# Transformer layer with adaptive modulation, two attention branches and a gated FFN

A Trainium2 kernel in Tile, and a series of changes to it. Each change is traced through the code, then its result is given.

Weight slices arrive by DMA in `raw` tiles, are split into float32r high and low parts in `hi` and `lo` tiles, and meet activations split the same way in three TensorE products per block, accumulated in `pm` PSUM tiles. When a group of slices is finished, ScalarE and VectorE evacuate it. Side work such as attention heads, transposes and row sums is written as Python generators on the threads `qa`, `qb`, `qc` and `qn`, which run first in, first out and are forced forward by `drain` calls. The order in which the code issues instructions gives each engine its program. Semaphores derived from tile accesses order the engines against each other, and a tag's slot is reused once the earlier tile's readers are done.

## The inputs

The reference program's inputs, by name, type and shape:

~~~text
x: float32 [1, 256, 2048]
c: float32 [1, 2048]
positions: int32 [1, 256]
norm1_gain: float32 [1, 2048]
norm2_gain: float32 [1, 2048]
w_ada: float32 [1, 2048, 12288]
b_ada: float32 [1, 12288]
w_in: float32 [1, 2048, 16984]
gla_gate_up: float32 [1, 16, 1024]
gla_gate_bias: float32 [1, 1024]
gla_norm_gain: float32 [1, 2048]
w_branch_gla: float32 [1, 2048, 2048]
w_branch_dsa: float32 [1, 2048, 2048]
w_merge_out: float32 [1, 2048, 2048]
w_ffn_gate_up: float32 [1, 2048, 11264]
w_ffn_down: float32 [1, 5632, 2048]
final_norm_gain: float32 [2048]
~~~

## The kernel

This version passes the check below. Parts that the changes do not touch are left out, as marked.

~~~python
from collections import deque
from contextlib import ExitStack
import concourse.bass as bass
import concourse.tile as tile
from concourse import mybir
F32 = mybir.dt.float32
F32R = mybir.dt.float32r
I32 = mybir.dt.int32
AF = mybir.ActivationFunctionType
ALU = mybir.AluOpType
AX = mybir.AxisListType
PSUM = bass.MemoryType.PSUM
D = 2048
S = 256
KT = D // 128
DFF = 5632
EPS = 1e-6
C_Q, C_V, C_R, C_LR = 0, 2048, 4096, 6144
C_DQ, C_DK, C_DV, C_IDX, C_GA, C_GB = 6160, 8208, 10256, 12304, 12888, 14936
SMALL = (16, 8, 4, 2, 1)
RAW_BUFS = 3
EARLY_RAWS = 3
HL_BUFS = 4
AHEAD = 2
INIT_KTS = (4, 4, 4, 4)
ADA_DONE = 8
ADA_LEAD = (0, 2, 4)
MID = 2
NORM_STEPS = "p 01 11 p p 20 21 30 31"
NORM_DONE = "0000 1233 3333 4557 7777 7777"
SLOT = 3.6
ORDER = "d0 a0 a1 d1 a2 a3 d2 y0 y1 d3 y2 y3"
FF_PARTS = ((0, 4), (4, 4), (8, 3))
NEG = -1.0e30
FILL = -3.0e38
TAKEN = -3.4e38
TWO_PI_PARTS = (6.0, 0.25, 0.03125, 0.001953125, -1.7817820413768004e-05)
PI = 3.141592653589793
class Mm:
    def __init__(self, w, k0, nk, c0, nc, grp, first, last):
        self.w, self.k0, self.nk, self.c0, self.nc = w, k0, nk, c0, nc
        self.grp, self.first, self.last = grp, first, last
        self.by_token = self.defer = False
        self.home = ()
        self.ahead = AHEAD
class Grp:
    def __init__(self, act, evac, need=None, late=False, cost=0.6):
        self.act, self.evac, self.need, self.late, self.cost, self.ps = act, evac, need, late, cost, None
        self.mid = None
class Lr:
    pass
class Ada:
    def __init__(self, c0, nc, nseg, j0, nj, acc, pre=None):
        self.c0, self.nc, self.nseg, self.j0, self.nj, self.acc, self.pre = c0, nc, nseg, j0, nj, acc, pre
        self.by_seg = False
class Call:
    def __init__(self, fn):
        self.fn = fn
class Thread:
    def __init__(self):
        self.q, self.cur = deque(), None
    def add(self, gen):
        self.q.append(gen)
    def step(self):
        while True:
            if self.cur is None:
                if not self.q:
                    return None
                self.cur = self.q.popleft()
            try:
                return next(self.cur) or 0.0
            except StopIteration:
                self.cur = None
    def drain(self, until=lambda: False):
        while not until():
            if self.step() is None:
                return
def tile_layer(tc, x, c, positions, norm1_gain, norm2_gain, w_ada, b_ada, w_in, gate_up, gate_bias,
               gla_gain, w_gla, w_dsa, w_merge, w_ffn_up, w_ffn_down, final_gain, cst, out):
    nc = tc.nc
    pe, act, dve, pool, sp = nc.tensor, nc.scalar, nc.vector, nc.gpsimd, nc.sync
    with (
        tc.tile_pool(name="const", bufs=1) as cp,
        tc.tile_pool(name="stream", bufs=1) as stp,
        tc.tile_pool(name="big", bufs=1) as bp,
        tc.tile_pool(name="psum", bufs=1, space=PSUM) as pp,
        ExitStack() as late_pools,
        tc.manual_schedule(),
    ):
        early = ExitStack()
        wp = early.enter_context(tc.tile_pool(name="early", bufs=1))
        serial = [0]
        def name(s):
            serial[0] += 1
            return f"{s}_{serial[0]}"
        def psum_main():
            return pp.tile([128, 512], F32, tag="pm", bufs=4, name=name("pm"))
        def psum_aux():
            return pp.tile([128, 512], F32, tag="pa", bufs=3, name=name("pa"))
        def psum_held():
            return pp.tile([128, 512], F32, tag="ph", bufs=1, name=name("ph"))
        def g8(tag, dt=F32, shape=(128, D)):
            return bp.tile(list(shape), dt, tag=tag, bufs=1 if tag in ("gC", "gD") else 2, name=name(tag))
        def parts8(tag):
            return g8(tag, F32R, (128, 8, S))
        def hpair():
            return bp.tile([128, KT, 2, S], F32R, tag="h", bufs=1, name=name("h"))
        def work(tag, bufs, shape, dt=F32):
            return wp.tile(list(shape), dt, tag=tag, bufs=bufs, name=name(tag))
        def t4(tag):
            return work(tag, 4 if tag == "mm" else 1, [128, 2, 512])
        def t2(tag):
            return work(tag, 2, [128, 384])
        cc = cp.tile([128, 528], F32, name="cc")
        act.dma_start(cc, cst)
        ident, mask, invf = cc[:, 0:128], cc[:, 128:512], cc[:, 512:528]
        maskv = mask.rearrange("p (l t i) -> p l t i", l=6, t=2)
        craw = cp.tile([128, 16], F32, name="craw")
        sp.dma_start(craw, c.rearrange("(p j) -> p j", j=16))
        xs = [g8("gB") for _ in range(2)]
        for t in range(2):
            sp.dma_start(xs[t], x[t * 128:(t + 1) * 128, :])
        rows = work("rows", 1, [128, 2, 128])
        rows0, rows1 = rows[:, 0], rows[:, 1]
        act.dma_start(rows0[0:96, :], b_ada.rearrange("(r q) -> r q", q=128))
        act.dma_start(rows0[96:112, :], norm1_gain.rearrange("(r q) -> r q", q=128))
        act.dma_start(rows1[0:16, :], norm2_gain.rearrange("(r q) -> r q", q=128))
        act.dma_start(rows1[16:32, :], gla_gain.rearrange("(r q) -> r q", q=128))
        act.dma_start(rows1[32:40, :], gate_bias.rearrange("(r q) -> r q", q=128))
        posi = cp.tile([128, 2], I32, name="posi")
        act.dma_start(posi, positions.rearrange("(t p) -> p t", p=128), allow_slow_non_contiguous=True)
        ones = cp.tile([128, 128], F32, name="ones")
        pool.memset(ones, 1.0)
        half = cp.tile([128, 2], F32, name="half")
        pool.memset(half, -0.5)
        sc = cp.tile([128, 16], F32, name="sc")
        act.activation(sc, craw, AF.Silu)
        cols = cp.tile([128, 152], F32, name="cols")
        pcol = psum_aux()
        pe.transpose(pcol[:, 0:112], rows0[0:112, :], ident[0:112, 0:112])
        pe.transpose(pcol[:, 112:152], rows1[0:40, :], ident[0:40, 0:40])
        dve.tensor_copy(cols, pcol[:, 0:152])
        b_sh1, b_sc1, b_sh2, b_sc2 = (cols[:, i * 16:i * 16 + 16] for i in (0, 1, 3, 4))
        n1c, n2c, gngc, gbc = cols[:, 96:112], cols[:, 112:128], cols[:, 128:144], cols[:, 144:152]
        mods = cp.tile([128, 4, KT], F32, name="mods")
        A1, B1, A2, B2 = (mods[:, i, :] for i in range(4))
        posf = cp.tile([128, 2], F32, name="posf")
        ang = cp.tile([128, 2, 16], F32, name="ang")
        kf = cp.tile([128, 2, 16], F32, name="kf")
        sin = cp.tile([128, 2, 16], F32, name="sin")
        cos = cp.tile([128, 2, 16], F32, name="cos")
        def rope_tables():
            pool.tensor_copy(posf, posi)
            for t in range(2):
                dve.tensor_scalar_mul(ang[:, t], invf, posf[:, t:t + 1])
# ... lines 156 to 166 left out
        def rstd_of(ss, n, k):
            pool.tensor_scalar(ss, ss, 1.0 / n, EPS, ALU.mult, ALU.add)
            pool.tensor_tensor(ss, ss, half[:, 0:k], ALU.pow)
        def mean_of_three(ss):
            pool.tensor_tensor(ss[:, :, 0], ss[:, :, 0], ss[:, :, 1], ALU.add)
            pool.tensor_tensor(ss[:, :, 0], ss[:, :, 0], ss[:, :, 2], ALU.add)
            pool.tensor_scalar(ss[:, :, 0], ss[:, :, 0], 1.0 / D, EPS, ALU.mult, ALU.add)
        def last_rstd(dst, ss, t):
            pool.tensor_scalar(dst, ss[:, t, 3:4], 1.0 / D, ss[:, t, 0:1], ALU.mult, ALU.add)
            pool.tensor_tensor(dst, dst, half[:, 0:1], ALU.pow)
        qa, qb, qc, qn = Thread(), Thread(), Thread(), Thread()
        state = {}
        h1 = hpair()
        def act_h(h):
            return lambda kt: (h[:, kt, 0, :], h[:, kt, 1, :])
        def act_g8(hi, lo):
            return lambda kt: (hi[kt // 8][:, kt % 8, :], lo[kt // 8][:, kt % 8, :])
        items = []
        def add_group(w, c0, ncol, grp, k0=0, nkt=KT, extra=None):
            for k in range(k0, k0 + nkt, 4):
                nk = min(4, k0 + nkt - k)
                items.append(Mm(w, k, nk, c0, ncol, grp, k == k0, k + nk == k0 + nkt))
                if extra:
                    extra()
        def by_token(at):
            items[at].defer = items[at + 1].by_token = True
        def load(it):
            if it.extra:
                raw = work("raw", EARLY_RAWS, [128, D])
            else:
                raw = stp.tile([128, D], F32, tag="raw", bufs=RAW_BUFS, name=name("raw"))
# ... lines 198 to 224 left out
        def pre_mm(it, rests_last=False):
            it.hl = []
            if isinstance(it, Lr):
                it.both = (stp.tile([128, 1024], F32R, tag="hi", bufs=HL_BUFS, name=name("hi"))[:, 0:KT * 32]
# ... lines 229 to 238 left out
            for k in range(0, nk, per):
# ... lines 240 to 243 left out
                else:
                    hv, lv = (stp.tile([128, 1024], F32R, tag=v, bufs=HL_BUFS, name=name(v))[:, 0:m * ncol]
# ... lines 246 to 255 left out
        def pre(its):
            gens = [(pre_ada if isinstance(it, Ada) else pre_mm)(it) for it in its]
            while gens:
                for g in gens[:]:
                    if next(g, gens) is gens:
                        gens.remove(g)
# ... lines 262 to 274 left out
            def products(it, parts, k, t):
                kt = it.k0 + k
                if g.need:
                    g.need(kt, t)
                xh, xl = g.act(kt)
                hv, lv = parts[k]
                o = g.ps[t][:, 0:it.nc]
                a, b = xh[:, t * 128:(t + 1) * 128], xl[:, t * 128:(t + 1) * 128]
                pe.matmul(o, a, hv, start=it.first and k == 0, stop=False)
                pe.matmul(o, a, lv, start=False, stop=False)
                pe.matmul(o, b, hv, start=False, stop=it.last and k == it.nk - 1)
# ... lines 286 to 304 left out
            def loads():
                nonlocal ld
                while ld < len(raws):
                    kind = raws[ld].extra
                    held = sum(it.extra == kind for it in raws[pr:ld])
                    if held >= (EARLY_RAWS if kind else RAW_BUFS):
                        return
                    load(raws[ld])
                    ld += 1
# ... lines 314 to 330 left out
            def pre_steps(**order):
                nonlocal pr, pre_mms
                yield from pre_mm(raws[pr], **order)
                pr += 1
                pre_mms += 1
                loads()
# ... lines 337 to 367 left out
        def first_norm():
            ss = cp.tile([128, 2, 4], F32, name="ss1")
            for t in range(2):
                for n in range(4):
                    junk = psum_main()
                    act.activation(junk, xs[t][:, n * 512:(n + 1) * 512], AF.Square, accum_out=ss[:, t, n:n + 1])
            s1 = cp.tile([128, 2, 2], F32, name="s1")
            pool.tensor_tensor(s1, ss[:, :, 0:2], ss[:, :, 2:4], ALU.add)
            pool.tensor_tensor(s1[:, :, 0], s1[:, :, 0], s1[:, :, 1], ALU.add)
            rstd_of(s1[:, :, 0], D, 2)
            for t in range(2):
                act.mul(xs[t], xs[t], s1[:, t, 0:1])
        def mod_columns(ps, n, A, B, bsc, bsh, gain):
            dve.tensor_tensor(B, ps[:, 0:n], bsh, ALU.add)
            dve.tensor_tensor(A, ps[:, n:2 * n], bsc, ALU.add)
            dve.scalar_tensor_tensor(A, A, 1.0, gain, ALU.add, ALU.mult)
        def modulated(kts, h, A, B, temp, on_act, between=None):
            for kt in kts:
                src = xs[kt // 8][:, (kt % 8) * S:(kt % 8 + 1) * S]
                tmp = temp()
                act.activation(h[:, kt, 0, :], src, AF.Identity, bias=B[:, kt:kt + 1], scale=A[:, kt:kt + 1])
                if on_act:
                    act.activation(tmp, src, AF.Identity, bias=B[:, kt:kt + 1], scale=A[:, kt:kt + 1])
                else:
                    dve.tensor_scalar(tmp, src, A[:, kt:kt + 1], B[:, kt:kt + 1], ALU.mult, ALU.add)
                if between:
                    between(kt)
                dve.tensor_sub(h[:, kt, 1, :], tmp, h[:, kt, 0, :].bitcast(F32))
        adac = bp.tile([128, D], F32, tag="acc", bufs=1, name="acc")
        def column_sums(blocks, dst):
            for i in range(0, len(blocks), 4):
                ps = psum_aux()
                part = blocks[i:i + 4]
                for j, b in enumerate(part):
                    pe.transpose(ps[:, j * 128:(j + 1) * 128], b, ident)
                dve.reduce_sum(dst[:, i:i + len(part)], ps[:, 0:len(part) * 128].rearrange("p (j c) -> p j c", c=128), AX.X)
        def transpose_x():
            pts = {}
            for k in range(0, KT, 2):
                pts[k] = psum_main() if k % 4 else psum_aux()
                for i in range(2):
                    for t in range(2):
                        pe.transpose(pts[k][:, i * S + t * 128:i * S + t * 128 + 128],
                                     xs[t][:, (k + i) * 128:(k + i + 1) * 128], ident)
                for w in sorted(pts):
                    if min(2 * w + 4, KT) <= k + 2:
                        act.copy(xs[w // 8][:, (w % 8) * S:(w % 8 + 2) * S], pts.pop(w))
        def init_columns(s, k0, nk):
            a2 = init_acc(s, nk)
            pc = cp.tile([128, 2 * nk], F32, name=name("pc"))
            column_sums([a2[:, seg, a * 128:(a + 1) * 128] for seg in range(2) for a in range(nk)], pc)
            kk = slice(k0, k0 + nk)
            mod_columns(pc, nk, A1[:, kk], B1[:, kk], b_sc1[:, kk], b_sh1[:, kk], n1c[:, kk])
        def init_modulate(k0, nk, on_act=True, between=None):
            modulated(range(k0, k0 + nk), h1, A1, B1, lambda: work("mod", 2, [128, S]), on_act, between)
        def first_slice():
            split = state["pre_steps"](rests_last=True)
            next(split)
            init_columns(*slices[0])
            init_modulate(*slices[0][1:], False, lambda kt: kt % 2 == 0 and next(split, None))
            next(split, None)
# ... lines 429 to 431 left out
        def init_evac(s, g):
            dst = (qk, vv, rr)[g // 4]
            o = (g % 4) * 512
            def f(ps):
                for t in range(2):
                    d = dst[t][:, o:o + 512]
                    if s == 0:
                        act.copy(d, ps[t])
                    else:
                        dve.tensor_tensor(d, d, ps[t], ALU.add)
            return f
        def init_acc(s, nk):
            w = nk * 128
            a = adac[:, (s % 2) * 1024:(s % 2) * 1024 + 2 * w] if w <= 512 else adac[:, 0:2 * w]
            return a.rearrange("p (s n) -> p s n", s=2)
        def init_ada(s, k0, nk):
            w = nk * 128
            nj = max(1, D // (2 * w))
            nj = 16 // -(-16 // nj)
            a = init_acc(s, nk)
            return [Ada(k0 * 128, w, 2, j0, nj, lambda: a) for j0 in range(0, 16, nj)]
# ... lines 453 to 457 left out
        def first_transposes():
            first_norm()
            transpose_x()
# ... lines 461 to 480 left out
        def init_end():
            nonlocal wp
            early.close()
            wp = late_pools.enter_context(tc.tile_pool(name="work", bufs=1))
            rope_tables()
            state["gup"] = t4("fC")[0:32].rearrange("p a b -> p (a b)")
            for i in range(2):
                act.dma_start(state["gup"][i * 16:(i + 1) * 16], gate_up)
            state["at"] = work("AT", 1, [128, 3, 128])
            state["dg"] = work("dg", 1, [128, 2, 32])
            pool.memset(state["at"], 0.0)
            pool.memset(state["dg"], 0.0)
        items.append(Call(init_end))
        def lr_evac(ps):
            lrT = t2("PT")
            act.copy(lrT[0:32, 0:S], ps[0:32, 0:S])
            dve.tensor_tensor(lrT[0:16, 0:S], lrT[0:16, 0:S], ps[0:16, S:2 * S], ALU.add)
            state["lrT"] = lrT
            state["lr"] = True
            qa.add(gla())
# ... lines 501 to 573 left out
            def small(pg, l, lhs, rhs):
                for kb in range(8):
                    o = pg[(kb % 4) * 32:(kb % 4) * 32 + 32, (l * 2 + kb // 4) * 32:(l * 2 + kb // 4) * 32 + 32]
                    for d in range(2):
                        cs = slice(d * S + kb * 32, d * S + kb * 32 + 32)
                        pe.matmul(o, lhs[:, cs], rhs[:, cs], start=d == 0, stop=d == 1)
# ... lines 580 to 660 left out
        def scale_o(h):
            for t in range(2):
                r = rr[t][:, h * 512:(h + 1) * 512]
                dve.tensor_scalar_mul(r, r, hs[h][:, t:t + 1])
        def rope(v, nh, dh, rot, step):
            hf = rot // 2
            vt = v.rearrange("p t (h e) -> p t h e", e=dh)
            a, b = vt[:, :, :, 0:hf], vt[:, :, :, hf:rot]
            co, si = (w[:, :, ::step].unsqueeze(2).to_broadcast([128, 2, nh, hf]) for w in (cos, sin))
            tmp = work("rp", 1, [128, 2, 128])
            u, w = (tmp[:, i, 0:2 * nh * hf].rearrange("p (t h e) -> p t h e", t=2, h=nh) for i in range(2))
            pool.tensor_tensor(u, a, si, ALU.mult)
            pool.tensor_tensor(w, b, si, ALU.mult)
            pool.tensor_tensor(a, a, co, ALU.mult)
            pool.tensor_tensor(a, a, w, ALU.subtract)
            pool.tensor_tensor(b, b, co, ALU.mult)
            pool.tensor_tensor(b, b, u, ALU.add)
        ikw = cp.tile([128, 2, 72], F32, name="ikw")
        bias = cp.tile([128, 384], F32, name="bias")
        BT = ((0, 128), (128, 384))
        def idx_evac(g):
            def f(ps):
                if g == 0:
                    state["iq"] = t4("tm")
                iq = state["iq"]
                for t in range(2):
                    if g == 0:
                        act.copy(iq[:, t, 0:292], ps[t][:, 0:292])
                    else:
                        act.copy(iq[:, t, 292:512], ps[t][:, 0:220])
                        dve.tensor_copy(ikw[:, t], ps[t][:, 220:292])
                if g == 1:
                    qb.add(idx_transposes())
# ... lines 694 to 721 left out
        def idx(iqT, ikT):
            for h in range(8):
# ... lines 724 to 728 left out
                rl = t2("S")
                act.activation(rl[:, 0:384], ps[:, 0:384], AF.Relu, scale=0.125)
                for t, (a, b) in enumerate(BT):
                    w = ikw[:, t, 64 + h:65 + h]
                    if h == 0:
                        dve.tensor_scalar_mul(bias[:, a:b], rl[:, a:b], w)
                    else:
                        dve.scalar_tensor_tensor(bias[:, a:b], rl[:, a:b], w, bias[:, a:b], ALU.mult, ALU.add)
                if h % 2:
                    yield 1.4
            wk = t2("S")
            pool.affine_select(wk[:, 0:128], bias[:, 0:128], [[-1, 128]], ALU.is_ge, FILL, base=0, channel_multiplier=1)
            pool.affine_select(wk[:, 128:384], bias[:, 128:384], [[-1, 256]], ALU.is_ge, FILL, base=128, channel_multiplier=1)
            yield 0.1
            top = work("top", 2, [128, 8])
            for r in range(8):
                for a, b in BT:
                    dve.max(top, wk[:, a:b])
                    dve.match_replace(wk[:, a:b], top, wk[:, a:b], TAKEN)
                if r % 2:
                    yield 2.6
            dve.tensor_scalar(bias, wk[:, 0:384], TAKEN, -1.0, ALU.is_equal, ALU.add)
            dve.tensor_scalar_mul(bias, bias, -NEG)
            pool.affine_select(bias[:, 0:128], bias[:, 0:128], [[-1, 128]], ALU.is_ge, NEG, base=0, channel_multiplier=1)
            pool.affine_select(bias[:, 128:384], bias[:, 128:384], [[-1, 256]], ALU.is_ge, NEG, base=128, channel_multiplier=1)
            state["bias"] = True
            yield 0.8
        for g in range(2):
            add_group(w_in, C_IDX + g * 292, 292, Grp(act_h(h1), idx_evac(g)))
        seg_items = []
        accs = {}
        def seg_start(i):
            def f():
                if i == 0:
                    qa.drain(lambda: "gla" in state)
                elif i < 3:
                    reduce_columns(i - 1)
                accs["t"] = bp.tile([128, D], F32, tag="acc", bufs=1, name=name("acc"))
            return f
        def reduce_columns(i):
            dst, b = ((A2, b_sc2), (B2, b_sh2))[i]
            column_sums([accs["t"][:, a * 128:(a + 1) * 128] for a in range(KT)], dst)
            dve.tensor_tensor(dst, dst, b, ALU.add)
            if i == 0:
                dve.scalar_tensor_tensor(A2, A2, 1.0, n2c, ALU.add, ALU.mult)
        def bcast_row(tag, row):
            t = g8(tag)
            act.dma_start(t, row.unsqueeze(0).to_broadcast([128, D]))
            return t
        def reduce_rows(dst, n):
            o = slice(n * 512, (n + 1) * 512)
            ps = psum_aux()
            pe.matmul(ps, ones, accs["t"][:, o], start=True, stop=True)
            dve.tensor_tensor(dst[:, o], dst[:, o], ps, ALU.add)
        for i, seg in enumerate((4, 3, 2, 5)):
            for j in range(16):
                seg_items.append(Ada(seg * D, D, 1, j, 1, lambda: accs["t"].unsqueeze(1), seg_start(i) if j == 0 else None))
        every = [0]
        def spread(limit):
            def f():
                every[0] += 2
                if every[0] >= 3 and len(seg_items) > limit:
                    every[0] -= 3
                    items.append(seg_items.pop(0))
            return f
        heads = {}
        done_heads = [0]
        ob = {}
        def qk_evac(which, g):
            def f(ps):
                qb.drain()
                tm = t4("tm")
                for t in range(2):
                    if which == 0:
                        act.mul(tm[:, t], ps[t], 128 ** -0.5)
                    else:
                        dve.tensor_copy(tm[:, t], ps[t])
                qb.add(qk_transposes(which, g, tm))
            return f
        def qk_transposes(which, g, tm):
            rope(tm, 4, 128, 32, 1)
            yield 0.2
            yield 0.2
            qc.drain(lambda: done_heads[0] >= g * 4)
            dst = t4("fB" if which else "fA").rearrange("p a b -> p (a b)")
            heads[g, which] = dst
            for i in range(2):
                ps = psum_aux()
                for a in range(2):
                    for t in range(2):
                        pe.transpose(ps[:, a * S + t * 128:a * S + t * 128 + 128],
                                     tm[:, t, (i * 2 + a) * 128:(i * 2 + a + 1) * 128], ident)
                (act.copy if i else dve.tensor_copy)(dst[:, i * 512:(i + 1) * 512], ps)
                yield 0.4
        def v_evac(g):
            def f(ps):
                qc.drain(lambda: done_heads[0] >= g * 4)
                qa.drain(lambda: "z" in state)
                v = t4("fC")
                for t in range(2):
                    (act.copy if t else dve.tensor_copy)(v[:, t], ps[t])
                heads[g, 2] = v
                qc.add(attend(g))
            return f
        def attend(g):
            if g > 0:
                qa.drain(lambda: "gla" in state)
            ob[g] = g8(("gD", "gC", "gr", "gr")[g], F32R, (128, 4, 2, S))
            qb.drain(lambda: (g, 1) in heads and (g, 0) in heads)
            q, k, v = (heads.pop((g, i)) for i in range(3))
            pt = st = None
            for h in range(6):
                nst = npt = None
                if h < 4:
                    ps = psum_aux()
                    for t, (a, b) in enumerate(BT):
                        o = h * S + t * 128
                        pe.matmul(ps[:, a:b], q[:, o:o + 128], k[:, h * S:h * S + b - a], start=True, stop=True)
                    nst = t2("S")
                    dve.tensor_tensor(nst[:, 0:384], ps[:, 0:384], bias, ALU.add)
                    mx = work("mx", 2, [128, 2])
                    sm = work("sm", 2, [128, 2])
                    for t, (a, b) in enumerate(BT):
                        dve.reduce_max(mx[:, t:t + 1], nst[:, a:b], AX.X, negate=True)
                    for t, (a, b) in enumerate(BT):
                        act.activation(nst[:, a:b], nst[:, a:b], AF.Exp, bias=mx[:, t:t + 1], accum_out=sm[:, t:t + 1])
                if st is not None:
                    pq = psum_aux()
                    for i in range(3):
                        pe.transpose(pq[:, i * 128:(i + 1) * 128], st[:, i * 128:(i + 1) * 128], ident)
                    npt = t2("PT")
                    act.copy(npt[:, 0:384], pq[:, 0:384])
                if h < 4:
                    yield 1.3
# ... lines 863 to 865 left out
                if pt is not None:
                    po = psum_aux()
                    hh = h - 2
                    pe.matmul(po[:, 0:S], v[:, 0, hh * 128:(hh + 1) * 128], pt[:, 0:256], start=True, stop=False)
                    pe.matmul(po[:, 128:S], v[:, 1, hh * 128:(hh + 1) * 128], pt[:, 256:384], start=False, stop=True)
                    hi, lo = ob[g][:, hh, 0, :], ob[g][:, hh, 1, :]
                    act.copy(hi, po[:, 0:S])
                    dve.tensor_sub(lo, po[:, 0:S], hi.bitcast(F32))
                    done_heads[0] += 1
                st, pt = nst, npt
                yield 1.1
        def dsa_groups(g):
            ex = spread(16) if g >= 2 else None
            for which, c0 in ((0, C_DQ), (1, C_DK)):
                add_group(w_in, c0 + g * 512, 512, Grp(act_h(h1), qk_evac(which, g)), extra=ex)
            add_group(w_in, C_DV + g * 512, 512, Grp(act_h(h1), v_evac(g)), extra=ex)
        mm = {}
        mT = {}
        def gate_a_evac(n):
            def f(ps):
                mm[n] = t4("mm")
                for t in range(2):
                    act.activation(mm[n][:, t], ps[t], AF.Sigmoid)
            return f
        def y_a_evac(n):
            def f(ps):
                for t in range(2):
                    dve.tensor_tensor(mm[n][:, t], mm[n][:, t], ps[t], ALU.mult)
            return f
        def gate_b_evac(n):
            def f(ps):
                state["sg"] = t4(("fA", "fB")[n % 2])
                for t in range(2):
                    act.activation(state["sg"][:, t], ps[t], AF.Sigmoid)
            return f
        def y_b_evac(n):
            def f(ps):
                sg = state["sg"]
                for t in range(2):
                    dve.tensor_tensor(sg[:, t], sg[:, t], ps[t], ALU.mult)
                    dve.tensor_tensor(mm[n][:, t], mm[n][:, t], sg[:, t], ALU.add)
                qb.add(m_transposes(n))
            return f
        def split_transposes(src, kt0, dst):
            for i in range(2):
                ps = psum_aux()
                for a in range(2):
                    for t in range(2):
                        pe.transpose(ps[:, a * S + t * 128:a * S + t * 128 + 128],
                                     src[:, t, (i * 2 + a) * 128:(i * 2 + a + 1) * 128], ident)
                kt = kt0 + i * 2
                hi = dst[kt // 8][:, kt % 8:kt % 8 + 2, :].rearrange("p a t -> p (a t)")
                lo = dst[2 + kt // 8][:, kt % 8:kt % 8 + 2, :].rearrange("p a t -> p (a t)")
                act.copy(hi, ps)
                dve.tensor_sub(lo, ps, hi.bitcast(F32))
                yield 0.7
        def m_transposes(n):
            if n == 0:
                for i in range(4):
                    mT[i] = parts8("gA" if i < 2 else "gB")
            yield
            for cost in split_transposes(mm[n], n * 4, mT):
                state["mT"] = state.get("mT", 0) + 2
                yield cost
        act_oa = lambda kt: (oa[kt // 8][:, kt % 8, :], oa[2 + kt // 8][:, kt % 8, :])
        act_ob = lambda kt: (ob[kt // 4][:, kt % 4, 0, :], ob[kt // 4][:, kt % 4, 1, :])
        act_m = lambda kt: (mT[kt // 8][:, kt % 8, :], mT[2 + kt // 8][:, kt % 8, :])
        def gate_a_groups(n):
            add_group(w_in, C_GA + n * 512, 512, Grp(act_h(h1), gate_a_evac(n)))
        def y_a_groups(n):
            add_group(w_gla, n * 512, 512, Grp(act_oa, y_a_evac(n), lambda kt, t: qa.drain()), extra=spread(16))
        for kind, n in ORDER.split():
            {"d": dsa_groups, "a": gate_a_groups, "y": y_a_groups}[kind](int(n))
        for n in range(4):
            add_group(w_in, C_GB + n * 512, 512, Grp(act_h(h1), gate_b_evac(n)), extra=spread(16))
            add_group(w_dsa, n * 512, 512, Grp(act_ob, y_b_evac(n), lambda kt, t: qc.drain()), extra=spread(16))
        x1 = [None, None]
        late = {}
        def merge_start():
            for t in range(2):
                x1[t] = g8(("gC", "gD")[t])
                act.dma_start(x1[t], x[t * 128:(t + 1) * 128, :])
            late["h2"] = hpair()
            late["g1"] = bcast_row("gr", b_ada[2 * D:3 * D])
            late["g1_done"] = 0
            qb.add(g1_rows())
        items.append(Call(merge_start))
        ss2 = cp.tile([128, 2, 4], F32, name="ss2")
        def merge_token(n, t, ps):
            o = x1[t][:, n * 512:(n + 1) * 512]
            tmp = late["tmp"][:, t]
            dve.tensor_tensor(tmp, late["g1"][:, n * 512:(n + 1) * 512], ps[t], ALU.mult)
            dve.tensor_tensor(o, o, tmp, ALU.add)
            act.activation(ps[t], o, AF.Square, accum_out=ss2[:, t, n:n + 1])
        def merge_evac(n):
            def f(ps):
                if n == 3:
                    qn.step()
                    return
                qb.drain(lambda: late["g1_done"] > n)
                late["tmp"] = t4("fC")
                for t in range(2):
                    merge_token(n, t, ps)
                if n == 2:
                    mean_of_three(ss2)
            return f
        def merge_mid(ps):
            qb.drain()
            late["tmp"] = t4("fC")
            late["normed"] = -1
            qn.add(second_norm(ps))
            qn.step()
        def g1_rows():
            for n in range(4):
                reduce_rows(late["g1"], n)
                late["g1_done"] = n + 1
                yield 0.7
        def need_m(kt, t):
            if kt >= 12:
                qb.drain(lambda: state.get("mT", 0) > kt)
        for n in range(4):
            add_group(w_merge, n * 512, 512, Grp(act_m, merge_evac(n), need_m))
        by_token(-2)
        items[-1].grp.mid = merge_mid
        def second_norm(last):
            h2 = late["h2"]
            xn = [t4("mm") for n in range(4)]
            tmps = [t4(f) for f in ("fA", "fB")]
            s2 = cp.tile([128, 2], F32, name="s2")
            def rstd(t):
                last_rstd(s2[:, t:t + 1], ss2, t)
            def scale(n, t):
                dve.tensor_scalar_mul(xn[n][:, t], x1[t][:, n * 512:(n + 1) * 512], s2[:, t:t + 1])
            def transposes(n, t):
                ps = psum_aux()
                for a in range(4):
                    pe.transpose(ps[:, a * 128:(a + 1) * 128], xn[n][:, t, a * 128:(a + 1) * 128], ident)
                return ps
            def modulate(n, t, ps, a0, na):
                tmp = tmps[t][:, n % 2]
                for a in range(a0, a0 + na):
                    kt = n * 4 + a
                    src, dst = ps[:, a * 128:(a + 1) * 128], tmp[:, a * 128:(a + 1) * 128]
                    if t:
                        dve.tensor_scalar(dst, src, A2[:, kt:kt + 1], B2[:, kt:kt + 1], ALU.mult, ALU.add)
                    else:
                        act.activation(dst, src, AF.Identity, bias=B2[:, kt:kt + 1], scale=A2[:, kt:kt + 1])
                hi, lo = (h2[:, n * 4 + a0:n * 4 + a0 + na, v, t * 128:(t + 1) * 128] for v in range(2))
                tv = tmp.rearrange("p (a t) -> p a t", a=4)[:, a0:a0 + na]
                act.copy(hi, tv)
                return lambda: dve.tensor_sub(lo, tv, hi.bitcast(F32))
            merge_token(3, 0, last)
            rstd(0)
            scale(0, 0)
            ps = transposes(0, 0)
            scale(1, 0)
            ps1 = transposes(1, 0)
            split = state["pre_steps"]()
# ... lines 1024 to 1026 left out
            los = [modulate(0, 0, ps, a0, 2) for a0 in (0, 2)]
            lo = modulate(1, 0, ps1, 0, 4)
            yield
            los[0]()
            merge_token(3, 1, last)
            los[1]()
            rstd(1)
            lo()
            late["normed"] = 1
            yield
            split = state["pre_steps"]()
            lo = None
            done = 0
            todo = NORM_STEPS.split()
            steps = [(int(a[0]), int(a[1])) for a in todo if a != "p"]
            scale(*steps[0])
            for a in todo:
                if a == "p":
                    next(split, None)
                    continue
                n, t = steps[done]
                done += 1
                if done < 6:
                    scale(*steps[done])
                nlo = modulate(n, t, transposes(n, t), 0, 4)
                if lo:
                    lo()
                    late["normed"] = done
                    yield
                lo = nlo
            lo()
            late["normed"] = 7
            yield
        def need_h2(kt, t):
            n, k = divmod(kt, 4)
            qn.drain(lambda: late["normed"] >= int(NORM_DONE.split()[2 * t + n if n < 2 else n + 2][k]))
        act_h2 = lambda kt: (late["h2"][:, kt, 0, :], late["h2"][:, kt, 1, :])
        ff = {}
        def up_evac(which, n, kt0):
            def f(ps):
                if which == 0:
                    ff["a"] = t4(("fA", "fB")[n % 2])
                    for t in range(2):
                        act.activation(ff["a"][:, t], ps[t], AF.Silu)
                else:
                    a = ff["a"]
                    for t in range(2):
                        dve.tensor_tensor(a[:, t], a[:, t], ps[t], ALU.mult)
                    qb.add(ff_transposes(a, kt0))
            return f
        def ff_transposes(a, kt0):
            if kt0 == 0:
                late["act"] = [parts8("gA" if i < 2 else "gB") for i in range(4)]
                late["ready"] = 0
            yield
            for cost in split_transposes(a, kt0, late["act"]):
                late["ready"] += 2
                yield cost
        act_ff = lambda kt: (late["act"][kt // 8][:, kt % 8, :], late["act"][2 + kt // 8][:, kt % 8, :])
        def free_acc():
            qb.drain(lambda: late["g1_done"] > 3)
            return bp.tile([128, D], F32R, tag="acc", bufs=1, name=name("acc"))
        def g2_start():
            late["g2"] = bcast_row("gr", b_ada[5 * D:6 * D])
            late["fg"] = g8("gr")
            act.dma_start(late["fg"], final_gain.unsqueeze(0).to_broadcast([128, D]))
        def g2_rows():
            for n in range(4):
                reduce_rows(late["g2"], n)
                late["g2_done"] = n + 1
                yield 0.7
        def down_token(n, t, ps, last):
            c = slice(n * 512, (n + 1) * 512)
            o = x1[t][:, c]
            tmp = late["tmp"][:, t]
            dve.tensor_tensor(tmp, late["g2"][:, c], ps[t], ALU.mult)
            dve.tensor_tensor(o, o, tmp, ALU.add)
            if last:
                act.activation(ps[t], o, AF.Square, accum_out=ss3[:, t, n:n + 1])
                if n < 3:
                    pool.tensor_tensor(o, o, late["fg"][:, c], ALU.mult)
        s3 = cp.tile([128, 2], F32, name="s3")
        def final_token(t):
            s = s3[:, t:t + 1]
            last_rstd(s, ss3, t)
            for n, eng in enumerate((act.mul, dve.tensor_scalar_mul, act.mul, None)):
                c = slice(n * 512, (n + 1) * 512)
                o = x1[t][:, c]
                if eng:
# ... lines 1116 to 1118 left out
                if n % 2:
                    c = slice((n - 1) * 512, (n + 1) * 512)
                    sp.dma_start(out[t * 128:(t + 1) * 128, c], x1[t][:, c])
        def down_evac(n, last):
            def f(ps):
                qb.drain(lambda: late["g2_done"] > n)
                late["tmp"] = t4("fC")
                for t in range(2):
                    down_token(n, t, ps, last)
                    if last and n == 3:
                        final_token(t)
                if last and n == 2:
                    mean_of_three(ss3)
            return f
        late["g2_done"] = 0
        ss3 = cp.tile([128, 2, 4], F32, name="ss3")
        for p, (g0, ng) in enumerate(FF_PARTS):
            ex = spread(0) if p == 0 else None
            at_first = len(items)
            for n in range(ng):
                if p == 0 and n == 1:
                    items.append(Call(g2_start))
                for which in range(2):
                    add_group(w_ffn_up, which * DFF + (g0 + n) * 512, 512,
                              Grp(act_h2, up_evac(which, n, n * 4), need_h2), extra=ex if n else None)
            if p == 0:
                by_token(at_first)
                items[at_first].ahead = AHEAD - 1
                items[at_first].home = (lambda: g8("gr", F32R), free_acc)
                items.append(Call(lambda: qb.add(g2_rows())))
            def need(kt, t, k0=g0 * 4, top=ng * 4 - 4):
                if kt - k0 >= top:
                    qb.drain(lambda: late["ready"] > kt - k0)
# ... lines 1152 to 1169 left out
_INS = [("x", (S, D)), ("c", (D,)), ("positions", (S,)), ("norm1_gain", (D,)), ("norm2_gain", (D,)),
# ... lines 1171 to 1173 left out
def kernel(**inputs):
# ... lines 1175 to 1180 left out
    for n, a in given:
        arrays[f"in_{n}_dram"] = a
        args.append(nc.dram_tensor(f"in_{n}_dram", a.shape, mybir.dt.from_np(a.dtype), kind="ExternalInput").ap())
    args.append(nc.dram_tensor("out_0_dram", (S, D), F32, kind="ExternalOutput").ap())
# ... lines 1185 to 1189 left out
~~~

## The check

Each version is built for the chip and then run in the instruction-level simulator with its race detector on. The run must end, and the outputs must be finite and agree with the reference within bounds. A version can fail by a data race (a PSUM bank conflict among them), a semaphore race, a deadlock, NaN or inf, wrong values, a read of memory that it has not written, or a refusal by the build. The simulator fills memory that was never written with NaN and refuses most reads of bytes that still belong to an earlier tile. Tile gives a tile its slot at its first write; tiles of one tag take their slots in the order in which the code first writes them, while other ready work may be reordered; a deadlock over slots is found when the kernel is built.

## Change 1, to the kernel above

~~~diff
--- before.py
+++ after.py
@@ -129,8 +129,8 @@
         act.dma_start(rows1[32:40, :], gate_bias.rearrange("(r q) -> r q", q=128))
         posi = cp.tile([128, 2], I32, name="posi")
         act.dma_start(posi, positions.rearrange("(t p) -> p t", p=128), allow_slow_non_contiguous=True)
-        ones = cp.tile([128, 128], F32, name="ones")
-        pool.memset(ones, 1.0)
+        ones = cp.tile([128, 128], F32R, name="ones")
+        act.activation(ones, cc[:, 0:128], AF.Identity, bias=1.0, scale=0.0)
         half = cp.tile([128, 2], F32, name="half")
         pool.memset(half, -0.5)
         sc = cp.tile([128, 16], F32, name="sc")
@@ -775,11 +775,19 @@
             t = g8(tag)
             act.dma_start(t, row.unsqueeze(0).to_broadcast([128, D]))
             return t
-        def reduce_rows(dst, n):
-            o = slice(n * 512, (n + 1) * 512)
-            ps = psum_aux()
-            pe.matmul(ps, ones, accs["t"][:, o], start=True, stop=True)
-            dve.tensor_tensor(dst[:, o], dst[:, o], ps, ALU.add)
+        def reduce_rows(dst, done):
+            for n in range(4):
+                o = slice(n * 512, (n + 1) * 512)
+                both = work("tm", 1, [128, 2, 512], F32R)
+                hv, lv = both[:, 0], both[:, 1]
+                act.copy(hv, accs["t"][:, o])
+                dve.tensor_sub(lv, accs["t"][:, o], hv.bitcast(F32))
+                yield 0.7
+                ps = psum_aux()
+                pe.matmul(ps, ones, hv, start=True, stop=False)
+                pe.matmul(ps, ones, lv, start=False, stop=True)
+                dve.tensor_tensor(dst[:, o], dst[:, o], ps, ALU.add)
+                late[done] = n + 1
         for i, seg in enumerate((4, 3, 2, 5)):
             for j in range(16):
                 seg_items.append(Ada(seg * D, D, 1, j, 1, lambda: accs["t"].unsqueeze(1), seg_start(i) if j == 0 else None))
@@ -809,6 +817,7 @@
             rope(tm, 4, 128, 32, 1)
             yield 0.2
             yield 0.2
+            yield 0.1
             qc.drain(lambda: done_heads[0] >= g * 4)
             dst = t4("fB" if which else "fA").rearrange("p a b -> p (a b)")
             heads[g, which] = dst
@@ -976,10 +985,7 @@
             qn.add(second_norm(ps))
             qn.step()
         def g1_rows():
-            for n in range(4):
-                reduce_rows(late["g1"], n)
-                late["g1_done"] = n + 1
-                yield 0.7
+            yield from reduce_rows(late["g1"], "g1_done")
         def need_m(kt, t):
             if kt >= 12:
                 qb.drain(lambda: state.get("mT", 0) > kt)
@@ -1091,10 +1097,7 @@
             late["fg"] = g8("gr")
             act.dma_start(late["fg"], final_gain.unsqueeze(0).to_broadcast([128, D]))
         def g2_rows():
-            for n in range(4):
-                reduce_rows(late["g2"], n)
-                late["g2_done"] = n + 1
-                yield 0.7
+            yield from reduce_rows(late["g2"], "g2_done")
         def down_token(n, t, ps, last):
             c = slice(n * 512, (n + 1) * 512)
             o = x1[t][:, c]
~~~

The change makes `ones` a float32r tile written by ScalarE, turns `reduce_rows` into a generator that multiplies `ones` by a high and a low part held in a `tm` tile, and adds a yield to `qk_transposes`. Two things are to be checked: whether each `tm` tile's last reader is issued before the next `tm` tile's first write, and whether `late[done]` rises only after that block of `dst` is complete.

The tag `tm` has one slot. In `reduce_rows` a tile is written by `act.copy(hv, ...)` and `dve.tensor_sub(lv, ...)`; after `yield 0.7` two matmuls read it, and only then does the loop take the next one. All eight such tiles come from `g1_rows` and `g2_rows` on `qb`, and `Thread` finishes one generator before popping another. The `tm` readers in `qk_transposes` stand earlier on the same `qb`. Every last reader is therefore issued before the next first write.

`late[done] = n + 1` follows the `stop=True` matmul and the VectorE add into `dst[:, o]`. `merge_evac` and `down_evac` drain until the count exceeds `n`, and `merge_mid` drains `qb` fully, so each multiply by the row is issued after its add. `free_acc` waits for 4, past the last read of `accs["t"]`.

`ones` is 0.0 · x + 1.0 and shares float32r with both parts, whose sum restores the block up to the rounding of `lv`. The added `yield 0.1` issues no instruction and precedes `heads[g, which] = dst`, for which `attend` drains; the steps after that line are unchanged.

Verdict: it passes the check.

Result: the version passed the check.

## Change 2, on top of change 1

~~~diff
--- before.py
+++ after.py
@@ -933,6 +933,7 @@
                 for i in range(4):
                     mT[i] = parts8("gA" if i < 2 else "gB")
             yield
+            yield
             for cost in split_transposes(mm[n], n * 4, mT):
                 state["mT"] = state.get("mT", 0) + 2
                 yield cost
@@ -985,7 +986,10 @@
             qn.add(second_norm(ps))
             qn.step()
         def g1_rows():
-            yield from reduce_rows(late["g1"], "g1_done")
+            for n in range(4):
+                reduce_rows(late["g1"], n)
+                late["g1_done"] = n + 1
+                yield 0.7
         def need_m(kt, t):
             if kt >= 12:
                 qb.drain(lambda: state.get("mT", 0) > kt)
~~~

The change adds a second bare yield to `m_transposes` and has `g1_rows` loop over four blocks itself, calling `reduce_rows(late["g1"], n)` and setting `late["g1_done"]`. Two things are to be checked: whether every `mT` block is written before the merge matmuls that read it, given that `need_m` drains only from `kt` 12, and whether each call in `g1_rows` adds its column sums to `late["g1"]`.

`m_transposes` entries stand on `qb`, a first-in, first-out queue. A bare `yield` issues no instruction and costs 0.0, so an entry takes four steps: two bare ones and two passes of `split_transposes`, each writing two `kt`. Blocks 8 to 11 are queued by `y_b_evac(2)`, with the eight items of gate 3 and y 3 before the merge; `need_m` drains for 12 to 15. The yield changes no operand, and the second place fails whatever happens here.

In the version it starts from, `reduce_rows(dst, done)` contains `yield 0.7`, so it is a generator function. `reduce_rows(late["g1"], n)` binds `n` to `done`, builds a generator object and drops it. None of the four calls runs the copy, the subtraction, the matmuls or the add.

`late["g1_done"]` still counts to 4, so every drain is satisfied. `late["g1"]` holds only the row `b_ada[2 * D:3 * D]` from `bcast_row`. `merge_token` scales the merge output by that bias without the conditioning sum, and `x1` and the output become finite but wrong.

Verdict: it gives wrong values.

Result: the version gave wrong values.

~~~text
output 0 (1, 256, 2048): relative error 1.256e+00 (under 2e-2 is asked for); farthest at (0, 179, 1175): -11.122130393981934 for 21.340208053588867
~~~

## Change 3, on top of change 1

~~~diff
--- before.py
+++ after.py
@@ -933,6 +933,7 @@
                 for i in range(4):
                     mT[i] = parts8("gA" if i < 2 else "gB")
             yield
+            yield
             for cost in split_transposes(mm[n], n * 4, mT):
                 state["mT"] = state.get("mT", 0) + 2
                 yield cost
@@ -1097,7 +1098,10 @@
             late["fg"] = g8("gr")
             act.dma_start(late["fg"], final_gain.unsqueeze(0).to_broadcast([128, D]))
         def g2_rows():
-            yield from reduce_rows(late["g2"], "g2_done")
+            for n in range(4):
+                reduce_rows(late["g2"], n)
+                late["g2_done"] = n + 1
+                yield 0.7
         def down_token(n, t, ps, last):
             c = slice(n * 512, (n + 1) * 512)
             o = x1[t][:, c]
~~~

The change adds a second bare yield to `m_transposes` and has `g2_rows` loop over four blocks itself, calling `reduce_rows(late["g2"], n)` and setting `late["g2_done"]`. Two things are to be checked: whether each call in `g2_rows` issues the matmuls and the add that complete its block of `late["g2"]`, and whether the `mT` blocks below `kt` 12 are written before the merge matmuls read them.

`late["g2"]` is filled by `bcast_row("gr", b_ada[5 * D:6 * D])`, so at first it holds the bias of the second gate alone. The column sums of segment 5, gathered in `accs["t"]`, have to be added by `reduce_rows`. In the version it starts from that function contains `yield 0.7`, which makes it a generator function. The new line `reduce_rows(late["g2"], n)` only creates a generator, with `n` taken for `done`, and discards it. In four trips no `act.copy`, no matmul on `ones` and no add into `dst[:, o]` is issued.

The loop itself sets `late["g2_done"]` to 1, 2, 3 and 4, so the drain in `down_evac` is satisfied. `down_token` then multiplies each down projection by the bare bias and adds it to `x1`. Every token's FFN term has the wrong gate.

At the other place, the bare yield issues nothing and `qb` keeps its order, with `need_m` draining for `kt` 12 to 15. It touches no operand of `late["g2"]`; the output is finite and wrong through the gate alone.

Verdict: it gives wrong values.

Result: the version gave wrong values.

~~~text
output 0 (1, 256, 2048): relative error 1.240e+00 (under 2e-2 is asked for); farthest at (0, 137, 733): -7.790549278259277 for 20.926504135131836
~~~
